# Quarter-sized gate/up weight loads for the last two experts, with the last expert's first two k-rows multiplied early

A Trainium2 kernel in raw Bass, reviewed for correctness before it was run.

## The reference

~~~python
import jax, jax.numpy as jnp
from jax import lax
import numpy as np
D_MODEL = 2048
BATCH = 1
SEQ = 256
DEPTH = 1
DEC_BATCH = 8
DEC_SEQ = 4
PAST_LEN = 2048
PAGE_SIZE = 128
D_MIX = D_MODEL
D_CONV = D_MIX // 2
D_POOL = D_MIX - D_CONV
CONV_HEADS = 8
CONV_WIDTH = 31
POOL_WINDOWS = (2, 4, 8, 16)
N_POOL_GROUPS = len(POOL_WINDOWS)
POOL_GROUP_DIM = D_POOL // N_POOL_GROUPS
POOL_MAX_W = max(POOL_WINDOWS)
N_EXPERT_GROUPS = 4
EXPERTS_PER_GROUP = 8
N_EXPERTS = N_EXPERT_GROUPS * EXPERTS_PER_GROUP
TOP_K_IN_GROUP = 2
D_EXPERT = 512
PROJ_COLS = 2 * D_CONV + D_POOL
EPS = 1e-6
kernel_name = "hymba_conv_pool_hiermoe_step"
def rmsnorm(x, g):
    xf = x.astype(jnp.float32)
    y = xf * lax.rsqrt(jnp.mean(xf * xf, axis=-1, keepdims=True) + EPS)
    return (y * g.astype(jnp.float32)).astype(x.dtype)
def layernorm(x, g, b):
    xf = x.astype(jnp.float32)
    mu = jnp.mean(xf, axis=-1, keepdims=True)
    var = jnp.mean(jnp.square(xf - mu), axis=-1, keepdims=True)
    y = (xf - mu) * lax.rsqrt(var + EPS)
    return (y * g.astype(jnp.float32) + b.astype(jnp.float32)).astype(x.dtype)
def conv_mixer(v, gate, buf, w_dw, b_dw, ln_g, ln_b):
    a = v * jax.nn.sigmoid(gate)
    ext = jnp.concatenate([buf.astype(a.dtype), a], axis=1)
    y = lax.conv_general_dilated(
        ext, w_dw[:, None, :], window_strides=(1,), padding='VALID',
        dimension_numbers=('NWC', 'WIO', 'NWC'), feature_group_count=D_CONV)
    y = layernorm(y + b_dw, ln_g, ln_b)
    return jax.nn.silu(y), ext[:, -(CONV_WIDTH - 1):]
def pool_mixer(u, buf, pos0, w_pool, pool_scale):
    B, T, _ = u.shape
    P = POOL_MAX_W - 1
    ext = jnp.concatenate([buf.astype(u.dtype), u], axis=1)
    c = jnp.cumsum(ext.astype(jnp.float32), axis=1)
    c = jnp.pad(c, ((0, 0), (1, 0), (0, 0)))
    pos = pos0 + jnp.arange(T, dtype=jnp.float32)
    means = []
    for g, w in enumerate(POOL_WINDOWS):
        sl = slice(g * POOL_GROUP_DIM, (g + 1) * POOL_GROUP_DIM)
        s = c[:, P + 1:P + 1 + T, sl] - c[:, P + 1 - w:P + 1 - w + T, sl]
        cnt = jnp.minimum(pos + 1.0, float(w))
        means.append(s / cnt[None, :, None])
    mean = jnp.concatenate(means, axis=-1)
    s = (mean - u.astype(jnp.float32)).astype(u.dtype)
    s = s.reshape(B, T, N_POOL_GROUPS, POOL_GROUP_DIM)
    out = jnp.einsum('btgc,gcd->btgd', s, w_pool).reshape(B, T, D_POOL) * pool_scale
    return out, ext[:, -P:]
def hier_moe(h, w_rg, b_rg, w_re, b_re, w_gate, w_up, w_down):
    B, T, D = h.shape
    hf = h.reshape(-1, D)
    N = hf.shape[0]
    glog = (hf @ w_rg).astype(jnp.float32) + b_rg.astype(jnp.float32)
    gprob = jax.nn.softmax(glog, axis=-1)
    g_sel = jnp.argmax(glog, axis=-1)
    p_g = jnp.take_along_axis(gprob, g_sel[:, None], axis=-1)
    elog = ((hf @ w_re).astype(jnp.float32) + b_re.astype(jnp.float32)).reshape(N, N_EXPERT_GROUPS, EXPERTS_PER_GROUP)
    elog_sel = jnp.take_along_axis(elog, g_sel[:, None, None], axis=1)[:, 0]
    top_v, top_i = lax.top_k(elog_sel, TOP_K_IN_GROUP)
    w_top = jax.nn.softmax(top_v, axis=-1) * p_g
    expert_id = g_sel[:, None] * EXPERTS_PER_GROUP + top_i
    gates = jnp.sum(jax.nn.one_hot(expert_id, N_EXPERTS, dtype=jnp.float32) * w_top[..., None], axis=1)
    y = jnp.zeros((N, D), jnp.float32)
    for e in range(N_EXPERTS):
        a = jax.nn.silu(hf @ w_gate[e]) * (hf @ w_up[e])
        y = y + gates[:, e:e + 1] * (a @ w_down[e]).astype(jnp.float32)
    return y.astype(h.dtype).reshape(B, T, D)
def layer(x, pos0, conv_buf, pool_buf, g_mix, w_in, w_dw, b_dw, ln_g, ln_b, w_pool, pool_scale, w_out,
          g_ffn, w_rg, b_rg, w_re, b_re, w_gate, w_up, w_down):
    h = rmsnorm(x, g_mix)
    p = h @ w_in
    v, gate, u = p[..., :D_CONV], p[..., D_CONV:2 * D_CONV], p[..., 2 * D_CONV:]
    yc, new_conv = conv_mixer(v, gate, conv_buf, w_dw, b_dw, ln_g, ln_b)
    yp, new_pool = pool_mixer(u, pool_buf, pos0, w_pool, pool_scale)
    x = x + jnp.concatenate([yc, yp], axis=-1) @ w_out
    x = x + hier_moe(rmsnorm(x, g_ffn), w_rg, b_rg, w_re, b_re, w_gate, w_up, w_down)
    return x, new_conv, new_pool
def setup_inputs(seed: int = 0) -> dict:
    key = jax.random.key(seed)
    ks = jax.random.split(key, 24)
    f = jnp.float32
    nrm = lambda k, shape, s: jax.random.normal(k, shape, f) * s
    return {
        "x_prompt": nrm(ks[0], (BATCH, SEQ, D_MODEL), 1.0),
        "x_sample": nrm(ks[1], (DEC_BATCH, DEC_SEQ, D_MODEL), 1.0),
        "state_conv": nrm(ks[2], (DEPTH, DEC_BATCH, CONV_WIDTH - 1, D_CONV), 0.5),
        "state_pool": nrm(ks[3], (DEPTH, DEC_BATCH, POOL_MAX_W - 1, D_POOL), 1.0),
        "g_mix": 1.0 + nrm(ks[4], (DEPTH, D_MODEL), 0.02),
        "w_in": nrm(ks[5], (DEPTH, D_MODEL, PROJ_COLS), D_MODEL ** -0.5),
        "w_dw": nrm(ks[6], (DEPTH, CONV_WIDTH, D_CONV), CONV_WIDTH ** -0.5),
        "b_dw": nrm(ks[7], (DEPTH, D_CONV), 0.02),
        "ln_g": 1.0 + nrm(ks[8], (DEPTH, D_CONV), 0.02),
        "ln_b": nrm(ks[9], (DEPTH, D_CONV), 0.02),
        "w_pool": nrm(ks[10], (DEPTH, N_POOL_GROUPS, POOL_GROUP_DIM, POOL_GROUP_DIM), POOL_GROUP_DIM ** -0.5),
        "pool_scale": 1.0 + nrm(ks[11], (DEPTH, D_POOL), 0.1),
        "w_out": nrm(ks[12], (DEPTH, D_MIX, D_MODEL), 0.5 * D_MIX ** -0.5),
        "g_ffn": 1.0 + nrm(ks[13], (DEPTH, D_MODEL), 0.02),
        "w_rg": nrm(ks[14], (DEPTH, D_MODEL, N_EXPERT_GROUPS), D_MODEL ** -0.5),
        "b_rg": nrm(ks[15], (DEPTH, N_EXPERT_GROUPS), 0.01),
        "w_re": nrm(ks[16], (DEPTH, D_MODEL, N_EXPERTS), D_MODEL ** -0.5),
        "b_re": nrm(ks[17], (DEPTH, N_EXPERTS), 0.01),
        "w_gate": nrm(ks[18], (DEPTH, N_EXPERTS, D_MODEL, D_EXPERT), D_MODEL ** -0.5),
        "w_up": nrm(ks[19], (DEPTH, N_EXPERTS, D_MODEL, D_EXPERT), D_MODEL ** -0.5),
        "w_down": nrm(ks[20], (DEPTH, N_EXPERTS, D_EXPERT, D_MODEL), D_EXPERT ** -0.5),
        "g_final": 1.0 + nrm(ks[21], (D_MODEL,), 0.02),
    }
def reference(x_prompt, x_sample, state_conv, state_pool, g_mix, w_in, w_dw, b_dw, ln_g, ln_b, w_pool,
              pool_scale, w_out, g_ffn, w_rg, b_rg, w_re, b_re, w_gate, w_up, w_down, g_final):
    xp, xs = x_prompt, x_sample
    conv_p, conv_s, pool_p, pool_s = [], [], [], []
    for l in range(DEPTH):
        wl = (g_mix[l], w_in[l], w_dw[l], b_dw[l], ln_g[l], ln_b[l], w_pool[l], pool_scale[l], w_out[l],
              g_ffn[l], w_rg[l], b_rg[l], w_re[l], b_re[l], w_gate[l], w_up[l], w_down[l])
        zc = jnp.zeros((xp.shape[0], CONV_WIDTH - 1, D_CONV), xp.dtype)
        zp = jnp.zeros((xp.shape[0], POOL_MAX_W - 1, D_POOL), xp.dtype)
        xp, ncp, npp = layer(xp, 0, zc, zp, *wl)
        xs, ncs, nps = layer(xs, PAST_LEN, state_conv[l], state_pool[l], *wl)
        conv_p.append(ncp); conv_s.append(ncs); pool_p.append(npp); pool_s.append(nps)
    y_prompt = rmsnorm(xp, g_final)
    y_sample = rmsnorm(xs, g_final)
    return (y_prompt, y_sample, jnp.stack(conv_p), jnp.stack(conv_s), jnp.stack(pool_p), jnp.stack(pool_s))
_drawn_inputs = setup_inputs
def setup_inputs(seed=0):
    import zlib
    import numpy as np
    out = dict(_drawn_inputs(seed))
    spreads = {}
    factors = {'ln_g': 3.552, 'b_rg': 68.228, 'g_final': 21.127, 'ln_b': 10.268, 'b_re': 6.452}
    for name, (base, spread) in spreads.items():
        noise = np.random.default_rng([zlib.crc32(name.encode()), seed]).standard_normal(out[name].shape)
        drawn = base * np.exp(spread * noise) if base else spread * noise
        out[name] = __import__('jax').numpy.asarray(drawn.astype(out[name].dtype))
    for name, factor in factors.items():
        out[name] = (out[name] * factor).astype(out[name].dtype)
    return out
~~~

## The kernel before

This version passed the check below.

Parts that the change does not touch are left out, as marked.

~~~python
import concourse.bass as bass
from concourse import mybir
from contextlib import ExitStack
F32 = mybir.dt.float32
I32 = mybir.dt.int32
ALU = mybir.AluOpType
ACT = mybir.ActivationFunctionType
AXX = mybir.AxisListType.X
P = 128
D = 2048
KT = D // P
SEQ, NSEQ, SLEN = 256, 8, 4
NS = NSEQ * SLEN
NTOK = SEQ + NS
TS = (128, 128, 32)
T0 = (0, 128, 256)
TT = len(TS)
LANDING = (2, 0, 1)
assert sum(TS) == NTOK and T0[2] == SEQ and TS[2] == NS
QC = D // 4
CT = 8
DC = CT * P
W, HC = 31, 30
PERC = 2 * W + 4
HP = 15
AEXT = HC + NTOK
ULINE = HP + SEQ + NSEQ * (HP + SLEN)
SM0 = HP + SEQ
NE, NG, EG = 32, 4, 8
FE = 512
NR = NG + NE
EPS = 1e-6
BIG = 1e30
BLK = 64
CAP = 64
OVP = (2 * NTOK // CAP + 1) // 2
PAIRS = NE // 2
NBLK = 2 * (PAIRS + OVP)
PAD = 4096
AWAKE_START = (7, 4, 2)
AWAKE_SCALE = 8
HISTB = (4, 6, 7, 5, 4, 6)
AWAKE_ROUTE = (4, 2)
ROWB = (2, 3, 4, 0, 1)
SELB = (0, 1, 7, 0)
PARTB = ((0, 1, 6, 7), (4, 5, 2, 3))
GU_WORDS = KT * 2 * FE
WD_WORDS = (FE // P) * D
O_HT = 0
O_UL = O_HT + KT * NTOK
O_HIST = O_UL + CT * ULINE
O_ST = O_HIST + CT * NSEQ * HC
O_PROW = O_ST + CT * NTOK
O_AW = O_PROW + DC
O_HW = O_AW + 2 * AEXT
O_ACC = O_HW + 2 * NSEQ * (HC + SLEN)
O_VW = O_ACC + 2 * NTOK
O_SG = O_VW + 2 * NTOK
assert O_SG + 2 * NTOK <= GU_WORDS and CT * NTOK <= GU_WORDS - O_AW
O_MIX = GU_WORDS
O_WDR = O_MIX + CT * NTOK
O_WS = O_HIST
assert 4 * ULINE <= CT * NSEQ * HC
O_YC = O_MIX + KT * NTOK
O_AK = O_YC + CT * NTOK
AK = HC + NS
UK = HP + NS
O_UK = O_AK + CT * AK
# ... lines 69 to 71 left out
WSLOT = KT * 2 * P
# ... lines 73 to 87 left out
def hybrid_decoder_step(nc, x_prompt, x_sample, state_conv, state_pool, g_mix, w_in, w_dw, b_dw, ln_g, ln_b,
# ... lines 89 to 91 left out
    with ctx:
        def sb(name, shape, dt=F32):
            return ctx.enter_context(nc.sbuf_tensor(name, shape, dt))
        def sem(name):
            return ctx.enter_context(nc.semaphore(name))
        yexp_dram = nc.dram_tensor("expert_rows", [NTOK * 4, D // 2], F32).ap()
# ... lines 98 to 173 left out
        ps = [ctx.enter_context(nc.psum_tensor(f"bank{b}", [P, 512], F32)) for b in range(8)]
        def words(t, off, n, parts=P):
            return t[0:parts, off:off + n]
        def dyn(t, off, n, parts=P):
            return t[0:parts, bass.DynSlice(off, n)]
        nmean, lnv, lnr, lnt = (words(lns, a * NTOK, NTOK) for a in range(4))
        ylast = words(lns, 0, D // 2)
# ... lines 181 to 197 left out
        strow = words(arena, O_HT, 2 * DC, AK).rearrange("p (a c) -> p a c", a=2)
        wgu = words(arena, 0, GU_WORDS).rearrange("p (c g k f) -> p c g k f", c=2, g=2, k=8)
        wdn = [[words(arena, GU_WORDS + 2 * h * D, 2 * D) for h in range(2)],
               [words(xT, 0, 2 * D), words(stage, 2 * D, 2 * D)]]
        wgu_first = words(stage, D, D).rearrange("p (g k f) -> p g k f", g=2, k=2)
        wsl = [words(stage, a * WSLOT, WSLOT).rearrange("p (k c) -> p k c", k=KT) for a in range(2)]
        xgT = words(stage, 0, D).rearrange("p (k s) -> p k s", k=KT)
        xTk = xT[:, :].rearrange("p (k t) -> p k t", k=KT)
        x1p = x1r[:, :, :].rearrange("r t (k p) -> r t p k", k=KT)
# ... lines 207 to 221 left out
        last_hot = [words(x1w, c * TT * P, TT * P).rearrange("p (t s) -> p t s", t=TT) for c in range(2)]
        logT = words(x1w, 2 * NTOK, NTOK, BLK + NR)
        sq_sum = words(x1w, 0, 2 * NTOK).rearrange("p (j t) -> p j t", j=2)
        sq_pair = [words(ysb[:, s, :], 0, 2 * NTOK).rearrange("p (j t) -> p j t", j=2) for s in range(2)]
# ... lines 226 to 237 left out
        slot_in = [sem(f"slot_in{a}") for a in range(2)]
        first_in = sem("first_in")
        gu_in = [sem(f"gu_in{c}") for c in range(2)]
        wd_in = [[sem(f"wd_in{s}{h}") for h in range(2)] for s in range(2)]
        st_out = sem("st_out")
# ... lines 243 to 285 left out
        xgT_mm = sem("xgT_mm")
        gu_used = sem("gu_used")
        at_mm = sem("at_mm")
        wd_used = sem("wd_used")
# ... lines 290 to 349 left out
        wpool = w_pool[0].rearrange("g (a p) d -> p (g a) d", p=P)
        wgate = w_gate[0].rearrange("e (p k) f -> p e k f", p=P)
        wup = w_up[0].rearrange("e (p k) f -> p e k f", p=P)
        wdown = w_down[0].rearrange("e (h p j) d -> p e h j d", h=2, j=2)
        xs_rows = x_sample.rearrange("b t d -> (b t) d")
        COL = 2 * P
        @block.sync
        def _(sp):
# ... lines 358 to 367 left out
            for c in range(4):
                sp.wait_ge(vg_mm if c < 2 else u_mm, 14 + 2 * c if c < 2 else 2 * c - 2)
                sp.dma_start(wsl[c % 2], win[:, :, 2 * DC + (3 - c) * COL:2 * DC + (4 - c) * COL]).then_inc(slot_in[c % 2], 16)
            sp.wait_ge(u_mm, 6)
            sp.dma_start(wsl[0][:, 0:CT, :], wpool).then_inc(slot_in[0], 16)
            def load_gu(e, c, g, s=0):
                k = 2 if s == 1 and c == 0 else 8 * c
                w = (wgate, wup)[g][:, bass.DynSlice(e, 1), k:8 * c + 8, :].rearrange("p o k f -> p (o k f)")
                sp.dma_start(wgu[:, c, g, k - 8 * c:8, :].rearrange("p k f -> p (k f)"), w).then_inc(gu_in[c], 16)
            def load_first(e):
                for g, src in ((0, wgate), (1, wup)):
                    w = src[:, bass.DynSlice(e, 1), 0:2, :].rearrange("p o k f -> p (o k f)")
                    sp.dma_start(wgu_first[:, g, :, :].rearrange("p k f -> p (k f)"), w).then_inc(first_in, 16)
            def load_wd_part(e, s, h, j):
                w = wdown[:, bass.DynSlice(e, 1), h, j, :].rearrange("p o d -> p (o d)")
                sp.dma_start(wdn[s][h][:, j * D:(j + 1) * D], w).then_inc(wd_in[s][h], 16)
            def load_wd(e, s, h):
                w = wdown[:, bass.DynSlice(e, 1), h, :, :].rearrange("p o j d -> p (o j d)")
                sp.dma_start(wdn[s][h], w).then_inc(wd_in[s][h], 16)
            for c in range(8):
                if c == 0:
                    sp.wait_ge(u_mm, CT)
                elif c == 1:
                    sp.wait_ge(wp_mm, CT)
                else:
                    sp.wait_ge(o_mm, 2 * c - 2)
                sp.dma_start(wsl[(c + 1) % 2], wout[:, :, c * COL:(c + 1) * COL]).then_inc(slot_in[(c + 1) % 2], 16)
                if c == 1:
                    sp.wait_ge(st_out, 16 * 4)
                    sp.wait_ge(old_out, 16 * 2)
                if c in (1, 3, 4, 5):
                    load_gu(0, *((0, 0), (0, 1), (1, 0), (1, 1))[(1, 3, 4, 5).index(c)])
                if c == 6:
                    sp.wait_ge(mix_ready, CT)
                    load_wd_part(0, 0, 1, 1)
            sp.wait_ge(o_mm, KT - 2)
            load_wd_part(1, 1, 1, 0)
            load_wd_part(1, 1, 1, 1)
            sp.wait_ge(o_mm, KT)
            load_first(1)
            for h, j in ((0, 0), (0, 1), (1, 0)):
                load_wd_part(0, 0, h, j)
            for j in range(2):
                sp.wait_ge(row_mm, 2 * TT * (j + 1))
                load_wd_part(1, 1, 0, j)
            def gate_up(e, n, s):
                for c in range(2):
                    sp.wait_ge(gu_used, 4 * n + 2 * c - 2)
                    for g in range(2):
                        load_gu(e, c, g, s)
            def first_gate_up(e, n):
                sp.wait_ge(gu_used, 4 * n - 7)
                load_first(e)
            def down(e, n, s):
                for h in range(2):
                    sp.wait_ge(wd_used, 4 * n + 2 * h - 6)
                    load_wd(e, s, h)
            def next_weights(e):
                gate_up(e, e, 1)
                down(e + 1, e + 1, 0)
                gate_up(e + 1, e + 1, 0)
                first_gate_up(e + 2, e + 2)
            with sp.Fori(0, PAIRS - 2) as i:
                next_weights(2 * i + 1)
                down(2 * i + 3, 2 * i + 3, 1)
            next_weights(NE - 3)
            gate_up(NE - 1, NE - 1, 1)
            down(NE - 1, NE - 1, 1)
            sp.wait_ge(over_ready, 1)
            n_over = sp.value_load(eid_i[0:1, 2 * OVP:2 * OVP + 1], min_val=0, max_val=2 * OVP)
            with sp.If(n_over > 0):
                with sp.Fori(0, OVP) as j:
                    for s in range(2):
                        e = sp.value_load(eid_i[0:1, bass.DynSlice(2 * j + s, 1)], min_val=0, max_val=NE - 1)
                        if s == 1:
                            first_gate_up(e, NE + 2 * j + 1)
                        gate_up(e, NE + 2 * j + s, s)
                        down(e, NE + 2 * j + s, s)
                    for s in range(2):
                        sp.wait_ge(y_out[s], 16 * (PAIRS + j) + 16 - 16 * s)
                        sp.sem_inc(scattered, 1)
            by_token = yexp_dram.rearrange("(t c) d -> t (c d)", c=4)
            for h in range(2):
                sp.wait_ge(wd_in[1][h], 16 * (PAIRS - 1) + 32)
            sp.wait_ge(zero_out, 16)
            for s in range(2):
                sp.wait_ge(y_out[s], 16 * (PAIRS - s))
            sp.wait_ge(gu_used, 4 * (NE - 1) + 2)
            for t in range(2):
                for c in range(2):
                    sp.dma_start(yg[:, t, c, :], by_token[T0[t]:T0[t] + P, c * D:(c + 1) * D]).then_inc(yg_in[t][c], 16)
            sp.wait_ge(gu_used, 4 * NE)
            for c in range(2):
                sp.dma_start(yq[:, c, :], by_token[SEQ:NTOK, c * D:(c + 1) * D].rearrange("t (q d) -> q t d", q=4)).then_inc(yq_in[c], 16)
            sp.wait_ge(yq_in[1], 16)
            sp.dma_start(gfin, g_final[None, :].to_broadcast([P, D])).then_inc(gfin_in, 16)
            sp.dma_start(gfq, g_final.rearrange("(q o d) -> q o d", q=4, o=1).to_broadcast([4, NS, QC])).then_inc(gfin_in, 16)
            sp.wait_ge(out_ready, 1)
            sp.dma_start(y_prompt[0, 0:P, :], yg[:, 0, 0, :]).then_inc(fin_out, 16)
            for c in range(2):
                sp.wait_ge(out_ready, 2 + c)
                sp.dma_start(y_prompt[0, P:SEQ, c * (D // 2):(c + 1) * (D // 2)],
                             yg[:, 1, 0, c * (D // 2):(c + 1) * (D // 2)]).then_inc(fin_out, 16)
            sp.wait_ge(out_ready, 4)
            sp.dma_start(y_sample.rearrange("b t (q d) -> q (b t) d", q=4), yq[:, 0, :]).then_inc(fin_out, 16)
            sp.wait_ge(fin_out, 16 * 4)
        @block.tensor
        def _(pe):
            def stay_awake(n, bank=1):
                for _ in range(n):
                    pe.matmul(ps[bank][:, 0:P], ones[:, :], ones[:, :], start=True, stop=True)
            pe.wait_ge(const_ready, 2)
            for i, t in enumerate(LANDING):
# ... lines 481 to 493 left out
            for t in range(TT):
                last = pe.matmul(ps[4][:, T0[t]:T0[t] + TS[t]], ones[0:TS[t], :], diag[0:TS[t], t, 0:TS[t]], start=True, stop=True)
            last.then_inc(rbc_mm, 1)
            def taps_and_states():
# ... lines 498 to 516 left out
            def dense(bank, a, cc, rhs, order=range(KT), late=None, each=None, between=None):
                for n, k in enumerate(order):
                    if each:
                        pe.wait_ge(each, k + 1)
                    if late and n == KT // 2:
                        pe.wait_ge(*late)
                    if between and n == KT // 2:
                        between()
                    last = pe.matmul(ps[bank][:, 0:NTOK], wsl[a][:, k, cc * P:(cc + 1) * P], rhs[:, k, :],
                                     start=(n == 0), stop=(n == KT - 1))
                return last
            pe.wait_ge(half_in, 16)
            for cc in range(2):
                dense(cc, 0, cc, hT, late=(slot_in[0], 16) if cc == 0 else None, each=hT_ready if cc == 0 else None).then_inc(vg_mm, 1)
            taps_and_states()
            pe.wait_ge(slot_in[1], 16)
# ... lines 533 to 543 left out
            def channel_sum(bank, parts):
                for j in range(2):
                    last = pe.matmul(ps[bank][:, 0:NTOK], ones[:, :], parts[:, j, :], start=(j == 0), stop=(j == 1))
                return last
            def pool_inputs(m):
                c, r = m % 2, m // 2
                pe.wait_ge(slot_in[c], 16 * (5 + r))
                if r == 0:
                    pe.wait_ge(v_evac if c == 0 else g_evac, CT)
                else:
                    pe.wait_ge(u_evac[c], 2)
                for cc in range(2):
# ... lines 556 to 590 left out
            def router(n):
                for j in range(2):
                    pe.wait_ge(x1_ready[j], n + 1)
                    last = pe.matmul(ps[5][BLK * j:BLK * j + NR, 0:NTOK], wr3[:, 2 * n + j, :], xTk[:, 2 * n + j, :],
                                     start=False, stop=(n == KT // 2 - 1))
                return last
            def square_sums(parts):
                for part in parts:
                    for t in range(TT):
                        pe.matmul(ps[7][0:TS[t], t:t + 1], part[:, T0[t]:T0[t] + TS[t]], ones[:, 0:1], start=False, stop=False)
            def first_squares():
                pe.matmul(ps[7][:, 0:TT], zero[:, :], ones[:, 0:TT], start=True, stop=False)
                pe.wait_ge(sq_added, KT // 2 - 1)
                pe.wait_ge(x1_squared, KT // 2)
# ... lines 605 to 613 left out
            for n in range(KT):
                a = 1 - n % 4 // 2
                if n % 2 == 0:
                    pe.wait_ge(slot_in[a], 16 * (n // 4) + (16 * 7 if a else 16 * 8))
                if n >= 2:
                    pe.wait_ge(x1_ready[n % 2], n // 2)
                if n == 0:
                    dense(0, a, 0, mixT, order=pooled_first, late=(mix_ready, CT)).then_inc(o_mm, 1)
                    pe.wait_ge(st_ready, 4)
                    pe.wait_ge(wrs_ready, 1)
                    pe.matmul(ps[5][:, 0:NTOK], zero[:, :], mixT[:, 0, :], start=True, stop=False)
                else:
                    dense(n % 2, a, n % 2, mixT, between=first_squares if n == KT - 1 else None).then_inc(o_mm, 1)
                if n >= 2 and n % 2 == 0:
                    router(n // 2 - 1)
            token_rows(0)
            router(KT // 2 - 1).then_inc(router_mm, 1)
            pe.wait_ge(x1_squared, KT // 2 + 1)
            square_sums((sq_pair[1][:, 1, :],))
            pe.matmul(ps[7][:, 0:TT], zero[:, :], ones[:, 0:TT], start=False, stop=True).then_inc(norm_mm, 1)
            token_rows(1)
            token_rows(2)
            pe.wait_ge(both_ready, 1)
            pe.wait_ge(logT_ready, 1)
            for t in range(TT):
                last = pe.matmul(ps[6][0:TS[t], t * NR:(t + 1) * NR], logT[:, T0[t]:T0[t] + TS[t]], both[0:BLK + NR, :], start=True, stop=True)
            last.then_inc(logit_mm, 1)
            for i in range(3, 4 * TT):
                token_rows(i)
            for n, oh in enumerate((oh1, oh2)):
                pe.wait_ge(pick_ready, n + 1)
                pe.matmul(ps[6][:, 0:TT * NE], earlier[:, :], oh[:, :, :].rearrange("p t e -> p (t e)"), start=(n == 0), stop=False)
                for b in range(TT - 1):
                    last = pe.matmul(ps[6][:, (b + 1) * NE:TT * NE].rearrange("p (t e) -> p t e", e=NE), ones[:, :],
                                     oh[:, b:b + 1, :].to_broadcast([P, TT - 1 - b, NE]), start=False, stop=(n == 1 and b == TT - 2))
                if n == 0:
                    stay_awake(AWAKE_ROUTE[0], 5)
            last.then_inc(rank_mm, 1)
            for n, oh in enumerate((oh1, oh2)):
                for b in range(TT):
                    last = pe.matmul(ps[5][:, 0:NE], ones[0:TS[b], :], oh[0:TS[b], b, :], start=(n == 0 and b == 0), stop=(n == 1 and b == TT - 1))
            last.then_inc(rank_mm, 1)
            stay_awake(AWAKE_ROUTE[1], 7)
            pe.wait_ge(row_evac, 4 * TT)
            pe.wait_ge(rest_zero, 2)
            def select(m, b):
                if b == 0:
                    pe.wait_ge(hot_ready, m + 1)
                if b == 3:
                    pe.wait_ge(xgT_ready, 4 * m + 1)
                for k in range(4 * b, 4 * b + 4):
                    for t in range(TT):
                        last = pe.matmul(ps[SELB[b]][:, (k % 4) * P:(k % 4 + 1) * P], x1r[:, t, k * P:(k + 1) * P], hot[:, t, :],
                                         start=(t == 0), stop=(t == TT - 1))
                last.then_inc(xgT_mm, 1)
            def pair(i, first=False, ahead=True, last=False):
                for s in range(2):
                    n = 2 * i + s
                    for c in range(4):
                        if first and s == 0:
                            for b in ((0, 1), (), (2, 3), ())[c]:
                                select(0, b)
                        if s == 0:
                            pe.wait_ge(xgT_ready, 4 * i + c + 1)
                        if c % 2 == 0:
                            pe.wait_ge(gu_in[c // 2], 32 * n + 32)
                        if s == 1 and c == 0:
                            pe.wait_ge(first_in, 32 * i + 32)
                        for k in range(4 * c, 4 * c + 4):
                            w = wgu_first[:, :, k, :] if s == 1 and k < 2 else wgu[:, k // 8, :, k % 8, :]
                            for h in range(2):
                                mm = pe.matmul(ps[4 + s][BLK * h:BLK * (h + 1), :], xgT[:, k, BLK * s:BLK * (s + 1)],
                                                 w[:, :, 256 * h:256 * (h + 1)], start=(k == 0), stop=(k == KT - 1))
                        mm.then_inc(gu_used, 1)
                    if first and s == 1:
                        pe.wait_ge(dst_ready, 2)
                    if ahead:
                        for b in ((0,), (1, 2, 3))[s] if first else (2 * s, 2 * s + 1):
                            select(i + 1, b)
                    if last and s == 0:
                        pe.wait_ge(last_ready, 1)
                        for t in range(TT):
                            ins = pe.transpose(ps[7][:, T0[t]:T0[t] + TS[t]], last_hot[0][0:TS[t], t, :], ident[0:TS[t], 0:TS[t]])
                        ins.then_inc(last_mm, 1)
                    pe.wait_ge(a_ready, n + 1)
                    for j in range(2):
                        mm = pe.transpose(ps[6][:, j * P:(j + 1) * P], a_sb[:, j * P:(j + 1) * P], ident[:, :])
                    mm.then_inc(at_mm, 1)
                    pe.wait_ge(aT_ready, n + 1)
                    def down(q, m):
                        half, j = q // 2, q % 2
                        for h in range(2):
                            mm = pe.matmul(ps[2 + m][BLK * h:BLK * (h + 1), :],
                                           aT[:, j * P + BLK * half:j * P + BLK * (half + 1)],
                                           wdn[s][half][:, j * D + 1024 * h + 512 * m:j * D + 1024 * h + 512 * (m + 1)],
                                           start=(q == 0), stop=(q == 3))
                        return mm
                    if last and s == 1:
                        for m in range(2):
                            for q in range(4):
                                if m == 0 and q % 2 == 0:
                                    pe.wait_ge(wd_in[s][q // 2], 16 * i + 32)
                                mm = down(q, m)
                                if m == 1:
                                    mm.then_inc(wd_used, 1)
                                elif q == 3:
                                    mm.then_inc(last_down, 1)
                    else:
                        for q in range(4):
                            if q % 2 == 0:
                                pe.wait_ge(wd_in[s][q // 2], 16 * i + 32)
                            down(q, 0)
                            down(q, 1).then_inc(wd_used, 1)
                    if first and s == 0:
                        pe.wait_ge(oh_ready, 1)
                        for c in range(2 * TT):
                            pe.matmul(ps[7][:, 0:NBLK], ohw[0:TS[c % TT], c, :], ohb[0:TS[c % TT], c, :], start=(c == 0), stop=(c == 2 * TT - 1))
                        for c in range(2 * TT):
                            mm = pe.matmul(ps[7][:, BLK:BLK + NBLK], ohw[0:TS[c % TT], c, :], ohg[0:TS[c % TT], c, :], start=(c == 0), stop=(c == 2 * TT - 1))
                        mm.then_inc(tab_mm, 1)
            pair(0, first=True)
            with pe.Fori(1, PAIRS - 1) as i:
                pair(i)
            pe.wait_ge(over_ready, 1)
            n_over = pe.value_load(eid_i[0:1, 2 * OVP:2 * OVP + 1], min_val=0, max_val=2 * OVP)
            pair(PAIRS - 1, ahead=False, last=True)
            with pe.If(n_over > 0):
                with pe.Fori(0, OVP) as j:
                    for b in range(4):
                        select(PAIRS + j, b)
                    pair(PAIRS + j, ahead=False)
            pe.wait_ge(lastT_ready, 1)
            for t in range(2):
                if t == 1:
                    pe.wait_ge(act_over, 1)
                    pe.wait_ge(first_sum, 1)
                    pe.wait_ge(yg_in[1][1], 16)
                for m in range(2):
                    for h in range(2 * t):
                        d0 = 1024 * h + 512 * m
                        pe.matmul(ps[PARTB[t][2 * m + h]][:, :], ident[:, :], yg[:, t, 1, d0:d0 + 512], start=True, stop=False)
                    pe.wait_ge((y0_ready, y1_ready)[m], NE)
                    for h in range(2):
                        pe.matmul(ps[PARTB[t][2 * m + h]][:, :], lastT[BLK * h:BLK * (h + 1), T0[t]:T0[t] + P],
                                  ylast[BLK * h:BLK * (h + 1), 512 * m:512 * (m + 1)], start=(t == 0), stop=True).then_inc(part_mm, 1)
            pe.wait_ge(yq_in[1], 16)
            pe.wait_ge(part_added, 1)
            pe.matmul(ps[0][:, :], ident[:, :], yq[:, 1, :], start=True, stop=False)
            for m in range(2):
                ins = pe.matmul(ps[0][:, :], lastP[:, m, :], ylast[:, 512 * m:512 * (m + 1)], start=False, stop=(m == 1))
            ins.then_inc(part_mm, 1)
            pe.wait_ge(token_ready, 1)
            pe.wait_ge(squared2, 1)
            pe.wait_ge(part_added, 2)
            pe.matmul(ps[1][:, 0:TT], same_token[:, :], ssb[:, :], start=True, stop=True).then_inc(total_mm, 1)
        @block.scalar
        def _(act):
            vecs = ((g_mix, 0, 16), (g_ffn, 16, 32), (b_dw, 32, 40), (ln_g, 40, 48), (ln_b, 48, 56), (pool_scale, 56, 64))
            for v, a, b in vecs:
                act.dma_start(pv[a:b, :], v[0].rearrange("(j p) -> j p", p=P)).then_inc(pv_in, 16)
            act.wait_ge(const_ready, 2)
            act.activation(ssp[:, 0:1], ones[:, 0:1], ACT.Sqrt)
            for i, t in enumerate(LANDING):
                for b in range(4):
                    act.wait_ge(xT_mm, 4 * i + b + 1)
                    act.copy(xTk[:, 4 * b:4 * b + 4, T0[t]:T0[t] + TS[t]],
                             ps[b][:, 0:4 * TS[t]].rearrange("p (k t) -> p k t", k=4)).then_inc(xT_ready, 1)
            act.wait_ge(act_in, 1)
            act.activation(sq[:, :], va[:, :], ACT.Sqrt).then_inc(sqrt_done, 1)
            act.wait_ge(pvT_mm, 1)
# ... lines 784 to 870 left out
            for q in range(4):
                act.copy(x1q[NS * q:NS * (q + 1), :].rearrange("r (p k) -> r p k", k=KT), x1p[0:NS, 2, 32 * q:32 * (q + 1), :]).then_inc(x1q_ready, 1)
            def pair(i, first=False, last=False):
                for s in range(2):
                    n = 2 * i + s
                    if not (last and s == 1):
                        act.wait_ge(ysb_free[s], i + 1)
                    act.wait_ge(gu_used, 4 * n + 4)
                    act.activation(sl_sb[:, :], ps[4 + s][:, 0:256], ACT.Silu).then_inc(sl_ready, 1)
                    act.wait_ge(at_mm, n + 1)
                    act.copy(aT[:, :], ps[6][:, 0:256]).then_inc(aT_ready, 1)
                    if first and s == 0:
                        act.wait_ge(dst_ready, 2)
                    if last and s == 1:
                        act.wait_ge(zero_out, 16)
                        act.wait_ge(last_down, 1)
                        act.activation(ylast[:, 0:512], ps[2][:, :], ACT.Copy, scale=dyn(wslot, n, 1)).then_inc(y0_ready, 1)
                        act.wait_ge(wd_used, 4 * n + 4)
                        act.activation(ylast[:, 512:1024], ps[3][:, :], ACT.Copy, scale=dyn(wslot, n, 1)).then_inc(y1_ready, 1)
                    else:
                        act.wait_ge(wd_used, 4 * n + 4)
                        act.activation(ysb[:, s, 0:512], ps[2][:, :], ACT.Copy, scale=dyn(wslot, n, 1)).then_inc(y0_ready, 1)
            pair(0, first=True)
            with act.Fori(1, PAIRS - 1) as i:
                pair(i)
            act.wait_ge(over_ready, 1)
            n_over = act.value_load(eid_i[0:1, 2 * OVP:2 * OVP + 1], min_val=0, max_val=2 * OVP)
            pair(PAIRS - 1, last=True)
            with act.If(n_over > 0):
                with act.Fori(0, OVP) as j:
                    pair(PAIRS + j)
            act.activation(preload[:, :], ones[:, 0:1], ACT.Sqrt).then_inc(act_over, 1)
            act.copy(x1n.rearrange("r (p k) -> r p k", k=KT), x1p[:, 1, :, :]).then_inc(x1n_ready, 1)
# ... lines 904 to 906 left out
            for t in range(2):
                for c, to in ((0, ss), (1, ssp)):
                    act.wait_ge(part_added, 4 * t + 4 if c else 4 * t + 3)
                    act.activation(yg[:, t, 1, c * (D // 2):(c + 1) * (D // 2)], yg[:, t, 0, c * (D // 2):(c + 1) * (D // 2)],
                                   ACT.Square, accum_out=to[:, t:t + 1]).then_inc(act_chain, 1)
# ... lines 912 to 917 left out
        def _(dve):
# ... lines 919 to 943 left out
            for k in range(KT):
                if k % 4 == 0:
                    dve.wait_ge(xT_ready, 4 * (TT - 1) + k // 4 + 1)
                dve.scalar_tensor_tensor(out=hT[:, k, :], in0=xTk[:, k, :], scalar=pgm[:, k:k + 1], in1=ps[4][:, 0:NTOK],
                                         op0=ALU.mult, op1=ALU.mult).then_inc(hT_ready, 1)
            dve.tensor_tensor(both[:, :], ident[:, 0:NR], ident[:, BLK:BLK + NR], ALU.add).then_inc(both_ready, 1)
            with dve.Fori(0, 4) as g:
                for cc in range(2):
# ... lines 952 to 955 left out
                for w in range(W):
                    for cc in range(2):
                        src, dst = aw[:, cc, w:w + SEQ], acc[:, cc, 0:SEQ]
                        fin = dyn(arena, O_YC + (2 * g + cc) * NTOK, SEQ)
                        if w == 0:
                            ins = dve.tensor_scalar(dst, src, wdw[:, cc, 0:1], wdw[:, cc, W:W + 1], ALU.mult, ALU.add)
                        else:
                            dve.wait_ge(conv_chain, PERC * g + 2 * w + cc - 1)
                            ins = dve.scalar_tensor_tensor(out=(fin if w == W - 1 else dst), in0=src, scalar=wdw[:, cc, w:w + 1],
                                                           in1=dst, op0=ALU.mult, op1=ALU.add)
                        ins.then_inc(conv_chain, 1)
# ... lines 967 to 995 left out
            def add_squares(n):
                dve.wait_ge(x1_squared, n + 1)
                if n == 1:
                    dve.tensor_tensor(sq_sum, sq_pair[0], sq_pair[1], ALU.add).then_inc(sq_added, 2)
                else:
                    dve.wait_ge(sq_added, n)
                    dve.tensor_tensor(sq_sum, sq_sum, sq_pair[n % 2], ALU.add).then_inc(sq_added, 1)
            for n in range(KT):
                dve.wait_ge(o_mm, n + 1)
                dve.tensor_tensor(xTk[:, n, :], ps[n % 2][:, 0:NTOK], xTk[:, n, :], ALU.add).then_inc(x1_ready[n % 2], 1)
                if n >= 4 and n % 2 == 0:
                    add_squares(n // 2 - 1)
            dve.wait_ge(router_mm, 1)
            dve.tensor_copy(logT, ps[5][0:BLK + NR, 0:NTOK]).then_inc(logT_ready, 1)
            dve.wait_ge(norm_mm, 1)
            dve.tensor_scalar(va[:, :], ps[7][:, 0:TT], 1.0 / D, EPS, ALU.mult, ALU.add).then_inc(act_in, 1)
# ... lines 1012 to 1019 left out
            gl = lg[:, :, 0:NG]
            def over(a, n):
                return a.to_broadcast([P, TT, n])
            link(dve.tensor_reduce(g1[:, :, :], gl, AXX, ALU.max))
            dve.tensor_tensor(r4[:, :, :], gl, over(g1[:, :, :], NG), ALU.subtract).then_inc(act_in, 1)
            dve.wait_ge(act_in, 3)
            dve.wait_ge(const_ready, 3)
            iota4 = iof[:, None, 0:NG].to_broadcast([P, TT, NG])
            iota32 = iof[:, None, 0:NE].to_broadcast([P, TT, NE])
            def first(onehot, values, top, tmp, n, iota, mark=ALU.is_equal):
                link(dve.tensor_tensor(tmp, values, over(top, n), ALU.is_equal))
                link(dve.scalar_tensor_tensor(out=tmp, in0=tmp, scalar=-64.0, in1=iota, op0=ALU.mult, op1=ALU.add))
                link(dve.tensor_reduce(ix[:, :, :], tmp, AXX, ALU.min))
                link(dve.scalar_tensor_tensor(out=onehot, in0=iota, scalar=-64.0, in1=over(ix[:, :, :], n), op0=ALU.add, op1=mark))
            first(r4c[:, :, :], gl, g1[:, :, :], r4d[:, :, :], NG, iota4, mark=ALU.not_equal)
            link(dve.scalar_tensor_tensor(out=sel[:, :, :].rearrange("p t (g e) -> p t g e", g=NG),
                                          in0=r4c[:, :, :, None].to_broadcast([P, TT, NG, EG]), scalar=-BIG,
                                          in1=lg[:, :, NG:NR].rearrange("p t (g e) -> p t g e", g=NG), op0=ALU.mult, op1=ALU.add))
            link(dve.tensor_reduce(m1[:, :, :], sel[:, :, :], AXX, ALU.max))
            first(oh1[:, :, :], sel[:, :, :], m1[:, :, :], ra[:, :, :], NE, iota32)
            dve.sem_inc(pick_ready, 1)
            link(dve.scalar_tensor_tensor(out=sel[:, :, :].rearrange("p t e -> p (t e)"), in0=oh1[:, :, :].rearrange("p t e -> p (t e)"),
# ... lines 1042 to 1105 left out
            def results_table():
# ... lines 1107 to 1125 left out
                dve.wait_ge(tab_mm, 1)
                dve.tensor_copy(wslot[:, :], ps[7][:, BLK:BLK + NBLK]).then_inc(dst_ready, 1)
                dve.tensor_scalar(dst_i[:, :], ps[7][:, 0:NBLK], half[:, :], float(PAD), ALU.add, ALU.add).then_inc(dst_ready, 1)
            def rest_of_routing():
# ... lines 1130 to 1156 left out
            def last_one_hot():
# ... lines 1158 to 1161 left out
                link(dve.tensor_tensor(last_hot[0][:, :, 0:BLK], last_hot[0][:, :, 0:BLK], last_hot[1][:, :, 0:BLK], ALU.add))
                dve.tensor_copy(last_hot[0][:, :, BLK:P], last_hot[0][:, :, 0:BLK]).then_inc(last_ready, 1)
                link(dve.memset(lastP, 0.0))
            def pair(i, first=False, ahead=True, last=False):
                for s in range(2):
                    n = 2 * i + s
# ... lines 1168 to 1234 left out
        def _(pool):
# ... lines 1236 to 1317 left out
            def scatter_rows(rows, at, done):
                pool.indirect_dma_start(out=yexp_dram, out_offset=bass.IndirectOffsetOnAxis(ap=at, axis=0),
                                        in_=rows, in_offset=None, bounds_check=4 * NTOK - 1, oob_is_err=False).then_inc(done, 16)
            def scatter(i, last=False, over=False):
                for s in range(2):
                    n = 2 * i + s
# ... lines 1324 to 1327 left out
                    if not (isinstance(i, int) and i == 0):
                        pool.wait_ge(y_out[s], 16 * i - 16 * (s if over else 0))
                    pool.sem_inc(ysb_free[s], 1)
                    if isinstance(i, int) and i == 0:
# ... lines 1332 to 1351 left out
_INS = ["x_prompt", "x_sample", "state_conv", "state_pool", "g_mix", "w_in", "w_dw", "b_dw", "ln_g", "ln_b", "w_pool",
        "pool_scale", "w_out", "g_ffn", "w_rg", "b_rg", "w_re", "b_re", "w_gate", "w_up", "w_down", "g_final"]
_OUTS = [(1, SEQ, D), (NSEQ, SLEN, D), (1, 1, HC, DC), (1, NSEQ, HC, DC), (1, 1, HP, DC), (1, NSEQ, HP, DC)]
def kernel(**inputs):
# ... lines 1356 to 1361 left out
    for name in _INS:
        a = _np.ascontiguousarray(inputs[name])
        arrays[f"in_{name}_dram"] = a
        args.append(nc.dram_tensor(f"in_{name}_dram", a.shape, _mybir.dt.from_np(a.dtype), kind="ExternalInput").ap())
    for i, shape in enumerate(_OUTS):
        args.append(nc.dram_tensor(f"out_{i}_dram", shape, _mybir.dt.float32, kind="ExternalOutput").ap())
# ... lines 1368 to 1371 left out
~~~

## The change

At the end of the static expert schedule the tensor engine waits on half-matrix weight loads with nothing left to hide them. The change splits the gate and up loads of experts NE-2 and NE-1 into quarters. Each quarter is issued as soon as the previous expert has consumed the matching quarter and is waited for on its own, so matmuls can start after a smaller transfer. The last expert's first two k-rows, already held in `wgu_first`, are multiplied before the wait for the previous expert's activation. The overflow loop's `gu_in` targets move up by the 64 extra counts per half.

~~~diff
--- before.py
+++ after.py
@@ -414,8 +414,14 @@
                 for c in range(2):
                     sp.wait_ge(gu_used, 4 * n + 2 * c - 2)
                     for g in range(2):
                         load_gu(e, c, g, s)
+            def gate_up_quarters(e, n, s):
+                for c, k0, k1 in ((0, 2 * s, 4), (0, 4, 8), (1, 8, 12), (1, 12, 16)):
+                    sp.wait_ge(gu_used, 4 * n - 4 + k1 // 4)
+                    for g in range(2):
+                        w = (wgate, wup)[g][:, e:e + 1, k0:k1, :].rearrange("p o k f -> p (o k f)")
+                        sp.dma_start(wgu[:, c, g, k0 - 8 * c:k1 - 8 * c, :].rearrange("p k f -> p (k f)"), w).then_inc(gu_in[c], 16)
             def first_gate_up(e, n):
                 sp.wait_ge(gu_used, 4 * n - 7)
                 load_first(e)
             def down(e, n, s):
@@ -429,10 +435,13 @@
                 first_gate_up(e + 2, e + 2)
             with sp.Fori(0, PAIRS - 2) as i:
                 next_weights(2 * i + 1)
                 down(2 * i + 3, 2 * i + 3, 1)
-            next_weights(NE - 3)
-            gate_up(NE - 1, NE - 1, 1)
+            gate_up(NE - 3, NE - 3, 1)
+            down(NE - 2, NE - 2, 0)
+            gate_up_quarters(NE - 2, NE - 2, 0)
+            first_gate_up(NE - 1, NE - 1)
+            gate_up_quarters(NE - 1, NE - 1, 1)
             down(NE - 1, NE - 1, 1)
             sp.wait_ge(over_ready, 1)
             n_over = sp.value_load(eid_i[0:1, 2 * OVP:2 * OVP + 1], min_val=0, max_val=2 * OVP)
             with sp.If(n_over > 0):
@@ -665,27 +674,31 @@
                     for t in range(TT):
                         last = pe.matmul(ps[SELB[b]][:, (k % 4) * P:(k % 4 + 1) * P], x1r[:, t, k * P:(k + 1) * P], hot[:, t, :],
                                          start=(t == 0), stop=(t == TT - 1))
                 last.then_inc(xgT_mm, 1)
-            def pair(i, first=False, ahead=True, last=False):
+            def rows_by_gate_up(s, k0, k1):
+                for k in range(k0, k1):
+                    w = wgu_first[:, :, k, :] if s == 1 and k < 2 else wgu[:, k // 8, :, k % 8, :]
+                    for h in range(2):
+                        mm = pe.matmul(ps[4 + s][BLK * h:BLK * (h + 1), :], xgT[:, k, BLK * s:BLK * (s + 1)],
+                                       w[:, :, 256 * h:256 * (h + 1)], start=(k == 0), stop=(k == KT - 1))
+                return mm
+            def pair(i, first=False, ahead=True, last=False, over=False):
                 for s in range(2):
                     n = 2 * i + s
                     for c in range(4):
                         if first and s == 0:
                             for b in ((0, 1), (), (2, 3), ())[c]:
                                 select(0, b)
                         if s == 0:
                             pe.wait_ge(xgT_ready, 4 * i + c + 1)
-                        if c % 2 == 0:
-                            pe.wait_ge(gu_in[c // 2], 32 * n + 32)
-                        if s == 1 and c == 0:
+                        if last:
+                            pe.wait_ge(gu_in[c // 2], 32 * (NE - 2) + 64 * s + 32 * (c % 2 + 1))
+                        elif c % 2 == 0:
+                            pe.wait_ge(gu_in[c // 2], 32 * n + (96 if over else 32))
+                        if s == 1 and c == 0 and not last:
                             pe.wait_ge(first_in, 32 * i + 32)
-                        for k in range(4 * c, 4 * c + 4):
-                            w = wgu_first[:, :, k, :] if s == 1 and k < 2 else wgu[:, k // 8, :, k % 8, :]
-                            for h in range(2):
-                                mm = pe.matmul(ps[4 + s][BLK * h:BLK * (h + 1), :], xgT[:, k, BLK * s:BLK * (s + 1)],
-                                                 w[:, :, 256 * h:256 * (h + 1)], start=(k == 0), stop=(k == KT - 1))
-                        mm.then_inc(gu_used, 1)
+                        rows_by_gate_up(s, 2 if last and s == 1 and c == 0 else 4 * c, 4 * c + 4).then_inc(gu_used, 1)
                     if first and s == 1:
                         pe.wait_ge(dst_ready, 2)
                     if ahead:
                         for b in ((0,), (1, 2, 3))[s] if first else (2 * s, 2 * s + 1):
@@ -694,8 +707,10 @@
                         pe.wait_ge(last_ready, 1)
                         for t in range(TT):
                             ins = pe.transpose(ps[7][:, T0[t]:T0[t] + TS[t]], last_hot[0][0:TS[t], t, :], ident[0:TS[t], 0:TS[t]])
                         ins.then_inc(last_mm, 1)
+                        pe.wait_ge(first_in, 32 * i + 32)
+                        rows_by_gate_up(1, 0, 2)
                     pe.wait_ge(a_ready, n + 1)
                     for j in range(2):
                         mm = pe.transpose(ps[6][:, j * P:(j + 1) * P], a_sb[:, j * P:(j + 1) * P], ident[:, :])
                     mm.then_inc(at_mm, 1)
@@ -740,9 +755,9 @@
             with pe.If(n_over > 0):
                 with pe.Fori(0, OVP) as j:
                     for b in range(4):
                         select(PAIRS + j, b)
-                    pair(PAIRS + j, ahead=False)
+                    pair(PAIRS + j, ahead=False, over=True)
             pe.wait_ge(lastT_ready, 1)
             for t in range(2):
                 if t == 1:
                     pe.wait_ge(act_over, 1)
~~~

## The check

The check is the build for the chip, then a run in the instruction-level simulator with its race detector on. The run must end, and the outputs must be finite and agree with the reference within bounds. The ways it can end:

A. it passes
B. a data race: two accesses to the same memory (SBUF, PSUM or DRAM) that nothing orders, a PSUM bank conflict among them
C. a semaphore race: a wait that different increments can meet, or an increment or clear that is not ordered with a wait and can change what the wait sees
D. deadlock or hang: instructions wait on each other for ever, whether the build finds the cycle, the simulator stops, or the run times out
E. NaN or inf turns up in an output or on the way
F. wrong values: finite, but they differ from the reference by more than the check allows
G. a read of memory that was never written or still holds another tile's data, or an access out of bounds
H. the build refuses the kernel: no space, an operand or instruction that the hardware rules do not allow, or a check of the builder such as low-precision accumulation
I. the chip stops the program with an error

## The review, before the run

**Totals on `gu_in[c]`.** Experts 0 to NE-3 add 32 each, giving base B = 32*(NE-2) = 960. Each quarter is two DMAs of 16. NE-2 brings each half to 1024 and NE-1 brings it to 1088. The first overflow expert adds 32, reaching 1120, and its wait is 32*32 + 96 = 1120. Totals agree.

**Buffer reuse in `wgu`.** `sp.wait_ge(gu_used, 4 * n - 4 + k1 // 4)` releases quarter q after q+1 quarters of expert n-1. No slice is overwritten before its last matmul. The slices `k0 - 8 * c:k1 - 8 * c` are 0:4 or 2:4, then 4:8, 0:4 and 4:8. Safe.

**`first_in`.** There is one initial load, 14 in the loop and one for NE-1, so 16*32 = 512. The moved wait is 32*15 + 32 = 512, and overflow continues from there. `wgu_first` is refilled only after `gu_used` reaches 4*(NE-1)+1, when its early rows are done. Safe.

**Early rows in bank 5.** `rows_by_gate_up(1, 0, 2)` starts `ps[5]` before the wait for NE-2's `a_ready`. The bank's earlier readers served NE-3, and the tensor engine has already waited for NE-3's `a_ready`. Between rows 0-1 and rows 2-15 it writes only banks 6, 2 and 3, and bank 7 before that. The has_written bits of bank 5 therefore survive, and only k == 0 carries `start`. `xgT` is covered by the `xgT_ready` waits of s = 0.

**`gu_used`.** There are still four increments per expert. Consumers waiting for 4n+4 see finished sums.

**Deadlock.** SP order is unchanged: gate_up(NE-3), down(NE-2), NE-2's gate/up, `first_gate_up(NE-1)`, NE-1's gate/up. No wait there depends on a later load. None found.

**Shapes.** `e:e + 1` with a Python integer replaces `DynSlice(e, 1)`; the k and f merge is contiguous. Safe.

**Least trusted: intermediate waits on `gu_in`.** The tensor engine now executes `pe.wait_ge(gu_in[c // 2], 32 * (NE - 2) + 64 * s + 32 * (c % 2 + 1))`. For s = 0, c = 0 it waits for 992 and takes this to mean that both DMAs of k 0:4 landed.

SP releases k 0:4 at `gu_used` 4*(NE-3)+1 and k 4:8 at 4*(NE-3)+2. Both thresholds are reached by NE-3's matmuls, before the engine reaches the 992 wait. Four DMAs, two per quarter, can be in flight on `gu_in[0]`, worth 64 in all. The wait asks for 32 of them, and nothing says which.

Gate q0 plus gate q1 would satisfy it while up q0 is still landing, as would partial counts from all four. The Trainium skill's DMA page says that completion is not FIFO per issuing engine. It also says that two in-flight DMAs sharing a semaphore can satisfy a wait early.

The fault repeats. `gu_in[1]` has it for k 8:12 against 12:16. NE-1's first quarter needs only `gu_used` 4*(NE-2)+1, so it can be in flight before the wait for 1024 that guards NE-2's k 4:8. NE-1's own quarters share the same sums.

The old code avoided this. Two loads shared `gu_in[c]`, but the wait needed both, and the next pair was issued only after matmuls behind that wait. Elsewhere, separately awaited loads have their own semaphores: `half_in` beside `slot_in[0]`, `yg_in[t][c]`, `yq_in[c]`, `wd_in[s][h]`. The new quarters needed one semaphore each, or a gate on the earlier wait.

If the simulator lands one queue's DMAs in issue order, the numbers come out right. A detector that asks which increments can meet a wait should still refuse it. The same gap could instead be reported as a data race on `wgu`.

Chances: A 20%, B 10%, C 64%, D 2%, E 0.5%, F 1%, G 1%, H 1%, I 0.5%.

Forecast: C.

## The result

The version failed with a semaphore race.

~~~text
SemaphoreRace: PE (I-1777) waits for semaphore $114 gu_in0 >= 992, which can be met by SP (I-227) (incremented it to 976), SP (I-228) (incremented it to 992) and also by SP (I-230) (incremented it to 1008), SP (I-231) (incremented it to 1024): on hardware the wait may pass after either.
~~~

## The repair

A later version passed the same check. Against the failing version:

~~~diff
--- before.py
+++ after.py
@@ -231,18 +231,19 @@
         gfp_in = sem("gfp_in")
         wdr_in = sem("wdr_in")
         st_in = sem("st_in")
         wr_in = sem("wr_in")
         bias_in = sem("bias_in")
         gfin_in = sem("gfin_in")
         half_in = sem("half_in")
         slot_in = [sem(f"slot_in{a}") for a in range(2)]
         first_in = sem("first_in")
+        quarter_in = [sem(f"quarter_in{c}") for c in range(4)]
         gu_in = [sem(f"gu_in{c}") for c in range(2)]
         wd_in = [[sem(f"wd_in{s}{h}") for h in range(2)] for s in range(2)]
         st_out = sem("st_out")
         old_out = sem("old_out")
         y_out = [sem(f"y_out{s}") for s in range(2)]
         fin_out = sem("fin_out")
         prod_ready = sem("prod_ready")
         const_ready = sem("const_ready")
         pool_chain = sem("pool_chain")
@@ -414,19 +415,19 @@
                 for c in range(2):
                     sp.wait_ge(gu_used, 4 * n + 2 * c - 2)
                     for g in range(2):
                         load_gu(e, c, g, s)
             def gate_up_quarters(e, n, s):
                 for c, k0, k1 in ((0, 2 * s, 4), (0, 4, 8), (1, 8, 12), (1, 12, 16)):
                     sp.wait_ge(gu_used, 4 * n - 4 + k1 // 4)
                     for g in range(2):
                         w = (wgate, wup)[g][:, e:e + 1, k0:k1, :].rearrange("p o k f -> p (o k f)")
-                        sp.dma_start(wgu[:, c, g, k0 - 8 * c:k1 - 8 * c, :].rearrange("p k f -> p (k f)"), w).then_inc(gu_in[c], 16)
+                        sp.dma_start(wgu[:, c, g, k0 - 8 * c:k1 - 8 * c, :].rearrange("p k f -> p (k f)"), w).then_inc(quarter_in[k1 // 4 - 1], 16)
             def first_gate_up(e, n):
                 sp.wait_ge(gu_used, 4 * n - 7)
                 load_first(e)
             def down(e, n, s):
                 for h in range(2):
                     sp.wait_ge(wd_used, 4 * n + 2 * h - 6)
                     load_wd(e, s, h)
             def next_weights(e):
                 gate_up(e, e, 1)
@@ -686,21 +687,21 @@
                 for s in range(2):
                     n = 2 * i + s
                     for c in range(4):
                         if first and s == 0:
                             for b in ((0, 1), (), (2, 3), ())[c]:
                                 select(0, b)
                         if s == 0:
                             pe.wait_ge(xgT_ready, 4 * i + c + 1)
                         if last:
-                            pe.wait_ge(gu_in[c // 2], 32 * (NE - 2) + 64 * s + 32 * (c % 2 + 1))
+                            pe.wait_ge(quarter_in[c], 32 * s + 32)
                         elif c % 2 == 0:
-                            pe.wait_ge(gu_in[c // 2], 32 * n + (96 if over else 32))
+                            pe.wait_ge(gu_in[c // 2], 32 * n + (-32 if over else 32))
                         if s == 1 and c == 0 and not last:
                             pe.wait_ge(first_in, 32 * i + 32)
                         rows_by_gate_up(s, 2 if last and s == 1 and c == 0 else 4 * c, 4 * c + 4).then_inc(gu_used, 1)
                     if first and s == 1:
                         pe.wait_ge(dst_ready, 2)
                     if ahead:
                         for b in ((0,), (1, 2, 3))[s] if first else (2 * s, 2 * s + 1):
                             select(i + 1, b)
                     if last and s == 0:
~~~

## Which parts matter

Each of these was run through the same check:

- only the part of the repair at lines 240 to 240 (from `gu_in = [sem(f"gu_in{c}") for c in range(2)]`) of the failing version: failed with a semaphore race, as before
- the repair without its part at lines 423 to 423 (from `sp.dma_start(wgu[:, c, g, k0 - 8 * c:k1 - 8 * c, :].rearrange("p k f -`) of the failing version: deadlocked ("DeadlockException: Deadlock detected! / simulate(): machine quiescent with 48 timeline(s) still parked — deadlock: /   core 0 I-1777: parked on DeviceAcquire { device: Engine { engine: PE, component: WAIT_STAGE }, role: OTHER, parts: DeviceParts { mask: 65535, mode: 0 } }")
- the repair without its part at lines 695 to 697 (from `pe.wait_ge(gu_in[c // 2], 32 * (NE - 2) + 64 * s + 32 * (c % 2 + 1))`) of the failing version: deadlocked ("DeadlockException: Deadlock detected! / simulate(): machine quiescent with 48 timeline(s) still parked — deadlock: /   core 0 I-1777: parked on DeviceAcquire { device: Engine { engine: PE, component: WAIT_STAGE }, role: OTHER, parts: DeviceParts { mask: 65535, mode: 0 } }")

## Why

**The fault.** `gate_up_quarters` counts two quarters on one semaphore: every load ends in `.then_inc(gu_in[c], 16)`, and `c` is 0 for k 0:4 and for k 4:8. The tensor engine then tries to tell the quarters apart by value, with `pe.wait_ge(gu_in[c // 2], 32 * (NE - 2) + 64 * s + 32 * (c % 2 + 1))`.

**The arithmetic.** Experts 0 to 29 add 32 each to `gu_in[0]`, which gives 960. Expert NE-2 = 30 adds four increments of 16: gate and up of k 0:4 (976, 992), then gate and up of k 4:8 (1008, 1024). These are the four values in the message. The wait for 992 is s = 0, c = 0 of the last pair. No other wait on `gu_in[0]` has that target, because the loop stops at 960 and overflow starts at 1120.

**The order of events.** SP waits for `gu_used` of 4 * 30 - 4 + 1 = 117 before k 0:4, and 118 before k 4:8. Expert 29's matmuls supply 117 to 120, and the tensor engine runs them before it reaches the 992 wait. All four DMAs can therefore be in flight while it waits for 32 of their 64 counts. Nothing orders I-230 and I-231 behind the wait, so the tool says it "may pass after either".

By the same count the 1024 and 1056 waits are open on both semaphores. Expert 31's quarter 0 needs only 121, which comes before the 1024 wait on `gu_in[0]`. The 1088 waits are closed, since they need every quarter and overflow loads are released only later. The tool reported only the 992 case.

**The repair.** Three places act together:
- the four `quarter_in` semaphores;
- `.then_inc(quarter_in[k1 // 4 - 1], 16)`, one semaphore per quarter;
- `pe.wait_ge(quarter_in[c], 32 * s + 32)`.

A quarter's two loads bring 32, and the wait needs both. Expert 31's load of quarter c waits for `gu_used` 120 + c + 1. That increment comes from matmuls behind the wait for 32, so nothing else can meet the wait. This cures the fault by restoring one release per wait; it does not merely silence the check.

**The runs of parts.** Declaring the semaphores alone leaves the race as before. Without the increment part, SP's quarter loads come earlier in code and still count on `gu_in`. The tensor engine's later wait on `quarter_in[0]` then has no incrementer. Without the wait part, the loads count on `quarter_in`, `gu_in[0]` stops at 960, and the wait for 992 is never met. Both report I-1777 parked. The message does not name the semaphore; that part is read from the code. All three places are needed.

The change from `96` to `-32` follows from the move. `gu_in` stays at 960, the first overflow expert brings it to 992, and 32 * 32 - 32 = 992. It was removed only together with the wait, so its separate effect is not run, and nothing shown says whether the overflow branch was taken.

## On a chip

Yes, harm is possible: the Trainium skill's DMA page reports that two in-flight DMAs on one semaphore let a wait pass early on trn2, with stale partitions read afterwards. Here some SDMA engines could run ahead into k 4:8 while others still owe k 0:4, so the matmuls would read an earlier expert's weights (expert 29's in k 2:4, expert 28's in k 0:2, which expert 29 did not load into `wgu`) and give wrong sums with no error. No chip run of this kernel is shown, so how often it would happen is open.

## The review in hindsight

The review was right, and the deciding step was to compare release thresholds with the place of the wait: "Both thresholds are reached by NE-3's matmuls, before the engine reaches the 992 wait." The tool named that same wait and the same increments.

One supporting example is weak. "Gate q0 plus gate q1 would satisfy it while up q0 is still landing" treats each DMA as finishing whole and in any order. All these loads are 128-partition copies on SP's row, so by the DMA page each uses 16 engines. On each engine the increment lands only after that engine's earlier writes. Gate q1 complete on all 16 would thus imply up q0 complete. The review's other case, "partial counts from all four", is the one that stands: one engine three increments in, another only one.

The review also listed NE-1's own quarters as sharing "the same sums" without separating the 1088 waits, which its own method would have cleared.

## What to carry to other kernels

When a load is split into pieces that are waited for separately, list which pieces can be in flight at the moment of each wait. If the counts in flight exceed what the wait needs, a threshold on a shared semaphore does not say which piece landed. Give each piece its own semaphore, or hold back the next issue until work behind the earlier wait is done. Where a piece's semaphore is used again, as each `quarter_in[c]` is by expert 31, check that the next load on it is released only by work behind the earlier wait, or behind another wait for the same counts. Move the increment and the wait together, since moving only one ended in a deadlock here.
